# A change to a kernel

A Trainium2 kernel in raw Bass. Each change is traced through the code before it is run; then its result is given, and at the end why.

## The inputs

From the reference program:

~~~python
D_MODEL = 2048
BATCH = 1
SEQ = 256
DEPTH = 1
EPS = 1e-6
ROPE_THETA = 500000.0
GLA_HEADS = 4
GLA_DK = 128
GLA_DV = 256
GLA_LOWRANK = 16
GLA_TAU = 16.0
GLA_CHUNK = 64
NSA_HEADS = 16
NSA_GROUPS = 4
NSA_HPG = NSA_HEADS // NSA_GROUPS
NSA_DH = 128
ROPE_DIM = NSA_DH // 4
CMP_BLOCK = 32
CMP_STRIDE = 16
SLC_BLOCK = 64
SLC_TOPN = 16
WINDOW = 512
NSA_QCHUNK = 64
PEER_HEADS = 8
PEER_NKEYS = 128
PEER_EXPERTS = PEER_NKEYS * PEER_NKEYS
PEER_DKEY = 128
PEER_TOPK = 16
PEER_CHUNK = 128
NSA_Q_COLS = NSA_HEADS * NSA_DH
NSA_KV_COLS = NSA_GROUPS * NSA_DH
NSA_GATE_COLS = NSA_HEADS * 3
GLA_QK_COLS = GLA_HEADS * GLA_DK
GLA_V_COLS = GLA_HEADS * GLA_DV
MERGE_COLS = D_MODEL
IN_COLS = NSA_Q_COLS + 6 * NSA_KV_COLS + NSA_GATE_COLS + 2 * GLA_QK_COLS + 2 * GLA_V_COLS + GLA_LOWRANK + 2 * MERGE_COLS
kernel_name = "hybrid_gla_nsa_peer_block"
_drawn_inputs = setup_inputs
def setup_inputs(seed: int = 0) -> dict:
    key = jax.random.key(seed)
    ks = jax.random.split(key, 24)
    f32 = jnp.float32
    L, D = DEPTH, D_MODEL
    def nrm(k, shape, scale):
        return jax.random.normal(k, shape, f32) * scale
    offs = jax.random.randint(ks[1], (BATCH, 1), 0, 1024, dtype=jnp.int32)
    positions = offs + jnp.arange(SEQ, dtype=jnp.int32)[None, :]
    return {
        "x": nrm(ks[0], (BATCH, SEQ, D), 1.0),
        "positions": positions,
        "norm1_g": 1.0 + nrm(ks[2], (L, D), 0.02),
        "w_in": nrm(ks[3], (L, D, IN_COLS), D ** -0.5),
        "gla_w_decay": nrm(ks[4], (L, GLA_LOWRANK, GLA_QK_COLS), GLA_LOWRANK ** -0.5),
        "gla_b_decay": nrm(ks[5], (L, GLA_QK_COLS), 0.1),
        "gla_norm_g": 1.0 + nrm(ks[6], (L, GLA_DV), 0.02),
        "nsa_cmp_pos_k": nrm(ks[7], (L, CMP_BLOCK, NSA_DH), 0.02),
        "nsa_cmp_pos_v": nrm(ks[8], (L, CMP_BLOCK, NSA_DH), 0.02),
        "nsa_cmp_k_w1": nrm(ks[9], (L, CMP_BLOCK * NSA_DH, NSA_DH), (CMP_BLOCK * NSA_DH) ** -0.5),
        "nsa_cmp_k_w2": nrm(ks[10], (L, NSA_DH, NSA_DH), NSA_DH ** -0.5),
        "nsa_cmp_v_w1": nrm(ks[11], (L, CMP_BLOCK * NSA_DH, NSA_DH), (CMP_BLOCK * NSA_DH) ** -0.5),
        "nsa_cmp_v_w2": nrm(ks[12], (L, NSA_DH, NSA_DH), NSA_DH ** -0.5),
        "w_up_gla": nrm(ks[13], (L, GLA_V_COLS, D), GLA_V_COLS ** -0.5),
        "w_up_nsa": nrm(ks[14], (L, NSA_Q_COLS, D), NSA_Q_COLS ** -0.5),
        "w_out": nrm(ks[15], (L, D, D), D ** -0.5),
        "norm2_g": 1.0 + nrm(ks[16], (L, D), 0.02),
        "peer_w_q": nrm(ks[17], (L, D, PEER_HEADS * PEER_DKEY), D ** -0.5),
        "peer_sub_k1": nrm(ks[18], (L, PEER_HEADS, PEER_NKEYS, PEER_DKEY // 2), (PEER_DKEY // 2) ** -0.5),
        "peer_sub_k2": nrm(ks[19], (L, PEER_HEADS, PEER_NKEYS, PEER_DKEY // 2), (PEER_DKEY // 2) ** -0.5),
        "peer_u": nrm(ks[20], (L, PEER_EXPERTS, D), D ** -0.5),
        "peer_v": nrm(ks[21], (L, PEER_EXPERTS, D), PEER_HEADS ** -0.5),
        "final_g": 1.0 + nrm(ks[22], (D,), 0.02),
    }
def setup_inputs(seed=0):
    import zlib
    import numpy as np
    out = dict(_drawn_inputs(seed))
    spreads = {}
    factors = {'gla_norm_g': 3.463,
     'nsa_cmp_pos_k': 64.0,
     'nsa_cmp_pos_v': 18.763,
     'final_g': 8.01,
     'norm2_g': 3.212}
    for name, (base, spread) in spreads.items():
        noise = np.random.default_rng([zlib.crc32(name.encode()), seed]).standard_normal(out[name].shape)
        drawn = base * np.exp(spread * noise) if base else spread * noise
        out[name] = __import__('jax').numpy.asarray(drawn.astype(out[name].dtype))
    for name, factor in factors.items():
        out[name] = (out[name] * factor).astype(out[name].dtype)
    return out
~~~

## The kernel

This version passes the check below. Parts that the changes do not touch are left out, as marked.

~~~python
from contextlib import ExitStack
import concourse.bass as bass
import numpy as np
from concourse import mybir
F32 = mybir.dt.float32
F32R = mybir.dt.float32r
BF16 = mybir.dt.bfloat16
I32 = mybir.dt.int32
U32 = mybir.dt.uint32
ALU = mybir.AluOpType
ACT = mybir.ActivationFunctionType
AX = mybir.AxisListType
ds = bass.ds
P = 128
D = 2048
S = 256
NT = S // P
KC = D // P
NB = 512
CU = 4
UW = CU * NB
EPS = 1e-6
GLA_H, GLA_DK, GLA_DV, GLA_LR, GLA_TAU = 4, 128, 256, 16, 16.0
NSA_G, NSA_HPG, DH = 4, 4, 128
NSA_H = NSA_G * NSA_HPG
W1_SLOTS = 6
ROT = DH // 4
HALF = ROT // 2
ROPE_THETA = 500000.0
CMP_BLOCK, CMP_STRIDE = 32, 16
NCMP = (S - CMP_BLOCK) // CMP_STRIDE + 1
PEER_H, PEER_NK, PEER_DK, TOPK = 8, 128, 128, 16
SCALE = float(DH) ** -0.5
MASKED = -1e30
MASKED_MAX = -1e29
B_KCM, B_VCM, B_GQ, B_GK, B_GV, B_GR, B_KSL, B_VSL, B_KWN, B_VWN, B_NQ, B_GA, B_GB = 0, 1, 2, 3, 4, 6, 8, 9, 10, 11, 12, 16, 20
PROJ_BLOCKS = 24
A_BLOCKS = 8
UPB = KC // CU
UPG = GLA_H * GLA_DV // P // CU
U0 = PROJ_BLOCKS * UPB + 4 * (UPG + UPB) + 4 * UPB + 2 * UPB
V0 = U0 + PEER_NK
UNITS = V0 + PEER_NK
RAW = 2
SPLIT = 4
AHEAD = SPLIT - 1
LEVELS = [64, 32, 16, 8, 4, 2, 1]
NL = len(LEVELS) + 2
FIRST = 1
M_FIRST = 2
KL_POOL = 5
L128, LDIAG = len(LEVELS), len(LEVELS) + 1
ROUTES = NT * PEER_H
PICKS = PEER_H * TOPK
TB = 16
U_IT = PEER_NK // 8
I_T1, I_T2, I_T3 = 4, 8, 14
VB = 4
def hybrid_block(nc, io):
    ctx = ExitStack()
    with ctx:
        def sem(name):
            return ctx.enter_context(nc.semaphore(name))
        def place(stack, name, shape, dt=F32):
            return stack.enter_context(nc.sbuf_tensor(name, shape, dt))
        KB = 1024
        buf = {}
        def region(offset, limit, *specs):
            with ExitStack() as stack:
                if offset:
                    stack.enter_context(nc.sbuf_tensor(f"below_{specs[0][0]}", [P, offset], mybir.dt.uint8))
                size = 0
                for name, shape, *dt in specs:
                    dt = dt[0] if dt else F32
                    buf[name] = stack.enter_context(nc.sbuf_tensor(name, shape, dt))
                    size += -(-int(np.prod(shape[1:])) * (2 if dt == BF16 else 4) // 32) * 32
                assert offset + size <= limit, (specs[0][0], offset + size, limit)
        AT_W, AT_EVAC, AT_MIX, AT_YN, AT_NSA, AT_X, END = (n * KB - 192 for n in (1, 81, 89, 130, 162, 192, 208))
# ... lines 79 to 104 left out
        region(AT_EVAC, AT_MIX, ("keys", [P, PEER_H, 2 * PEER_NK]))
        region(AT_MIX, AT_MIX + 16 * KB, ("sc", [P, ROUTES, 2 * PEER_NK]))
        region(AT_NSA, AT_NSA + 8 * KB, ("qpT", [P, PEER_H, S]))
        region(AT_MIX + 16 * KB, AT_YN, ("hst", [P, 2, 4 * S]), ("hs", [P, 2, 2 * S]), ("rs_row", [P, S]), ("rt", [P, 3, ROUTES, TOPK]),
               ("gate_b", [P, TB, PEER_NK]))
        region(AT_NSA + 16 * KB, AT_X, ("rtT", [P, 3, S]), ("rt16", [P, 3, TB]),
               ("iota", [P, PEER_NK]), ("s_now", [P, 2, PEER_NK]), ("s_cut", [P, 2, PEER_NK]), ("v_top", [P, 2, TOPK]),
               ("i_top", [P, 2, TOPK], U32), ("if_top", [P, 2, TOPK]), ("cand", [P, TOPK, TOPK]), ("cand_cut", [P, TOPK, TOPK]),
               ("vals", [P, TOPK]), ("flat", [P, TOPK], U32), ("ab", [P, 2, TOPK], U32), ("abf", [P, 2, TOPK]),
               ("ones", [P, P]), ("rs_diag", [P, NT, P]), ("hot", [P, 2, TOPK, TOPK]), ("e12", [P, 2, TOPK]), ("rexp", [P, TOPK]), ("rst", [P, 4]))
        region(AT_NSA, AT_NSA + 16 * KB, ("hot1a", [P, TB, PEER_NK]), ("hot2a", [P, TB, PEER_NK]))
        region(AT_MIX, AT_MIX + 16 * KB, ("hot1b", [P, TB, PEER_NK]), ("hot2b", [P, TB, PEER_NK]))
        region(AT_EVAC, AT_MIX, ("gate_a", [P, TB, PEER_NK]))
        region(AT_MIX, AT_MIX + 16 * KB, ("h_in", [P, 2, VB, S]), ("g_tab", [P, S // TB, 2 * VB, TB]))
        region(AT_NSA, AT_NSA + 16 * KB, ("w_up", [P, 2, VB, S], F32R), ("w_low", [P, 2, VB, S], F32R))
        region(AT_YN, AT_NSA, ("out_t", [P, NT, D]))
        region(AT_MIX + 16 * KB, AT_YN, ("gf", [P, D]), ("sq_last", [P, D]))
        ident, rstd1, rstd2, stat, sq_x1, w_raw, w_hi, w_lo, evac = (buf["ident"], buf["rstd1"], buf["rstd2"], buf["stat"], buf["sq_x1"], buf["w_raw"], buf["w_hi"], buf["w_lo"], buf["evac"])
        ygT_hi, ygT_lo, ynT_hi, ynT_lo, x_nat, hT_hi, hT_lo, gates, cos_t = (buf["ygT_hi"], buf["ygT_lo"], buf["ynT_hi"], buf["ynT_lo"], buf["x_nat"], buf["hT_hi"], buf["hT_lo"], buf["gates"], buf["cos_t"])
# ... lines 124 to 127 left out
        kL, att_m, att_T, y_g, gst, qk_n, rot_n, v_n, qkT = (buf["kL"], buf["att_m"], buf["att_T"], buf["y_g"], buf["gst"], buf["qk_n"], buf["rot_n"], buf["v_n"], buf["qkT"])
        g_n, vc_n, sm, smc, mx, nmx, sums, wts, pT = (buf["g_n"], buf["vc_n"], buf["sm"], buf["smc"], buf["mx"], buf["nmx"], buf["sums"], buf["wts"], buf["pT"])
        pcT, mT_hi, mT_lo, g2, gab, qpT, keys, sc, hst = (buf["pcT"], buf["mT_hi"], buf["mT_lo"], buf["g2"], buf["gab"], buf["qpT"], buf["keys"], buf["sc"], buf["hst"])
        hs, rs_row, rt, gate_a, gate_b, rtT, rt16, iota, s_now = (buf["hs"], buf["rs_row"], buf["rt"], buf["gate_a"], buf["gate_b"], buf["rtT"], buf["rt16"], buf["iota"], buf["s_now"])
        s_cut, v_top, i_top, if_top, cand, cand_cut, vals, flat, ab = (buf["s_cut"], buf["v_top"], buf["i_top"], buf["if_top"], buf["cand"], buf["cand_cut"], buf["vals"], buf["flat"], buf["ab"])
        abf, hot, e12, rexp, rst, hot1a, hot2a, hot1b, hot2b, h_in = (buf["abf"], buf["hot"], buf["e12"], buf["rexp"], buf["rst"], buf["hot1a"], buf["hot2a"], buf["hot1b"], buf["hot2b"], buf["h_in"])
        g_tab, w_up, w_low, out_t, gf, sq_last = (buf["g_tab"], buf["w_up"], buf["w_low"], buf["out_t"], buf["gf"], buf["sq_last"])
        hots = ((hot1a, hot2a), (hot1b, hot2b))
        glr, newton, ones, rs_diag = buf["glr"], buf["newton"], buf["ones"], buf["rs_diag"]
        mrg = evac
        h2T = buf["h2T"]
        zT = kvT_c[:, 0, :, :].rearrange("p g t -> p (g t)")
        zA = kvT_c[:, 1, :, :].rearrange("p g t -> p (g t)")
        psum = ctx.enter_context(nc.psum_tensor("psum", [P, 8, NB], F32))
        hid = nc.dram_tensor("hid_scratch", [PEER_NK // 4, P, 4 * S], F32, kind="Internal").ap()
        tab = nc.dram_tensor("tab_scratch", [S // TB, P, PEER_NK, TB], F32, kind="Internal").ap()
        proj = nc.dram_tensor("proj_scratch", [PROJ_BLOCKS, P, NT, NB], F32, kind="Internal").ap()
        def sems(*names):
            return [sem(n) for n in names]
# ... lines 147 to 153 left out
        hi_done, lo_done, unit_done, evac_done = sems("hi_done", "lo_done", "unit_done", "evac_done")
# ... lines 155 to 168 left out
        x1_done, sq2, xg2_done, xt_done, x_hi, x_lo, ms2_done, sq2_done, rs2_done, h2_done = sems(
            "x1_done", "sq2", "xg2_done", "xg2_turned", "x_hi", "x_lo", "ms2_done", "sq2_done", "rs2_done", "h2_done")
        qpt_out, sc_done, sc_out, keys_in, iota_in, gf_in = sems("queryT_out", "sc_done", "sc_out", "keys_in", "iota_in", "gf_in")
        rsd_done, rs_row_done, rs_row_out, r_vals, r_exp, routed = sems(
            "rs_diag_done", "rs_row_done", "rs_row_out", "r_vals", "r_exp", "routed")
        hid_cross, hid_summed, hid_scaled, hid_gelu = sems("hid_cross", "hid_summed", "hid_scaled", "hid_gelu")
        hid_st = sems("hid_stored0", "hid_stored1")
        rt_turned, rt_out, rt16_done, hot1_done, hot2_done, tab_done, tab_out = sems(
            "rt_turned", "rt_out", "rt16_done", "hot1_done", "hot2_done", "tab_done", "tab_out")
        tab_st = sems("tab_stored0", "tab_stored1")
        v_in, prod_done, wup_done, wlow_done, acc_done = sems("v_operands_in", "prod_done", "w_up_done", "w_low_done", "acc_done")
        x2_done, fsq, fms, frs, out_done, out_st = sems("x2_done", "fsq", "fms", "frs", "out_done", "out_stored")
        block = ctx.enter_context(nc.Block())
        def wait_alone(eng, s, value):
            eng.wait_ge(s, value)
            eng.nop(nofuse=True)
        class Steps:
            def __init__(self, eng, s):
                self.eng, self.s, self.n, self.base = eng, s, 0, 0
# ... lines 188 to 216 left out
        def _(pool):
# ... lines 218 to 295 left out
            def v_load(i):
                pool.dma_start(h_in[:, :, :, :].rearrange("p a c t -> p a (c t)"),
                               hid[ds(i * 2, 2), :, :].rearrange("a p n -> p a n")).then_inc(v_in, 16)
                pool.dma_start(g_tab[:, :, :, :], tab[:, :, ds(i * 2 * VB, 2 * VB), :].rearrange("b p c t -> p b c t")).then_inc(v_in, 16)
            def hidden_scale(m, q):
                wait_alone(pool, hid_summed, m + 1)
                both = hs[:, q, :].rearrange("p (a t) -> p a t", a=2)
                pool.tensor_tensor(both, both, rs_row[:, None, :].to_broadcast([P, 2, S]), ALU.mult).then_inc(hid_scaled, 1)
            pool.wait_ge(rs_row_out, 1)
            with pool.Fori(0, I_T3 + 1) as i:
                for j in range(4):
                    hidden_scale(i * 4 + j, j % 2)
            pool.wait_ge(tab_done, S // TB)
            pool.wait_ge(hid_st[0], 16 * (I_T3 - 1))
            pool.wait_ge(hid_st[1], 16 * (I_T3 - 1))
            pool.wait_ge(tab_st[0], 16 * 10)
            pool.wait_ge(tab_st[1], 16 * 6)
            v_load(0)
            for m in range(4 * (I_T3 + 1), 4 * U_IT):
                hidden_scale(m, m % 2)
            pool.wait_ge(hid_st[0], 16 * U_IT)
            pool.wait_ge(hid_st[1], 16 * U_IT)
            pool.dma_start(gf[:, :], io["gf"].partition_broadcast(P)).then_inc(gf_in, 16)
            with pool.Fori(1, PEER_NK // (2 * VB)) as i:
                wait_alone(pool, wlow_done, i * 2)
                v_load(i)
        @block.scalar
        def _(act):
            for s in (g_sig, g_yhi, o_hi, pt_a, m_hi, x_hi):
                act.sem_inc(s, FIRST)
# ... lines 326 to 517 left out
            def route_exp(u):
                act.wait_ge(r_vals, u + 1)
                act.activation(rexp[:, :], vals[:, :], ACT.Exp, bias=rst[:, 0:1], accum_out=rst[:, 1:2]).then_inc(r_exp, 1)
            def table_out(tb, half, prior):
                act.wait_ge(tab_done, tb + 1)
                if prior is not None:
                    act.wait_ge(tab_st[half], 16 * prior)
                dst = (gate_a, gate_b)[half]
                act.activation(dst[:, :, :].rearrange("p a b -> p (a b)").rearrange("p (c t) -> p t c", t=TB),
                               psum[:, 4:8, :].rearrange("p b (t c) -> p (b t) c", c=PEER_NK), ACT.Copy).then_inc(tab_out, 1)
                act.wait_ge(tab_out, tb + 1)
                dram = tab[tb] if isinstance(tb, int) else tab[ds(tb, 1), :, :, :].rearrange("a p c t -> p (a c) t")
                act.dma_start(dram, dst[:, :, :].rearrange("p a b -> p (a b)").rearrange("p (c t) -> p c t", t=TB)).then_inc(tab_st[half], 16)
            def picks_out(t):
                act.wait_ge(rt_turned, t + 1)
                act.activation(rtT[:, :, t * P:(t + 1) * P], psum[:, 4, 0:3 * P].rearrange("p (w n) -> p w n", w=3), ACT.Copy).then_inc(rt_out, 1)
            def hidden_out(i, j):
                m, half = i * 4 + j, j // 2
                act.wait_ge(hid_scaled, m + 1)
                if j % 2 == 0 and not (isinstance(i, int) and i == 0):
                    act.wait_ge(hid_st[half], i * 16)
                o = (j % 2) * 2 * S
                act.activation(hst[:, half, o:o + 2 * S], hs[:, j % 2, :], ACT.Gelu_apprx_tanh).then_inc(hid_gelu, 1)
                if j % 2 == 1:
                    act.wait_ge(hid_gelu, m + 1)
                    dst = hid[2 * i + half] if isinstance(i, int) else hid[ds(i * 2 + half, 1), :, :].rearrange("a p n -> p (a n)")
                    act.dma_start(dst, hst[:, half, :]).then_inc(hid_st[half], 16)
            def hidden(i, routes=False, tile=None, one=False, two=False):
                for k in range(8):
# ... lines 547 to 551 left out
                    if k % 2 == 1:
                        m, j = i * 4 + k // 2, k // 2
                        act.wait_ge(unit_done, i * 8 + (U0 + k + 1))
                        if not (isinstance(i, int) and m < 2):
                            act.wait_ge(hid_gelu, m - 1)
                        act.activation(hs[:, j % 2, :].rearrange("p (a t) -> p a t", a=2), psum[:, 2 * (j % 2):2 * (j % 2) + 2, S:2 * S], ACT.Copy).then_inc(hid_cross, 1)
                        if j:
                            hidden_out(i, j - 1)
                        elif not (isinstance(i, int) and i == 0):
                            hidden_out(i - 1, 3)
                    if k == 6 and one:
                        first = isinstance(i, int) and i == I_T1
                        table_out(i - I_T1, 0, None if first else i - I_T1)
                    if k % 4 == 3 and two:
                        j, half = i - I_T2, k // 4
                        first = isinstance(i, int) and i == I_T2
                        prior = j + (I_T2 - I_T1) if half == 0 else None if first else j
                        table_out(j * 2 + (I_T2 - I_T1 + half), half, prior)
                    if k == 4 and isinstance(i, int) and i == U_IT - 1:
                        weights_upper(0, 0)
            def weights_upper(m, half):
                act.wait_ge(prod_done, m + 1)
                act.activation(w_up[:, half, :, :], h_in[:, half, :, :], ACT.Copy).then_inc(wup_done, 1)
            hidden(0, routes=True)
            with act.Fori(1, I_T1) as i:
                hidden(i, routes=True)
# ... lines 578 to 586 left out
            def experts_out(i, last=False):
                for k in range(8):
                    if not (last and k + AHEAD >= 8):
                        hi(i * 8 + (V0 + k + AHEAD), k + AHEAD)
                    if k == 0:
                        weights_upper(i * 2 + 1, 1)
                    if k == 4 and not last:
                        weights_upper(i * 2 + 2, 0)
            experts_out(0)
            with act.Fori(1, PEER_NK // 8 - 1) as i:
                experts_out(i)
            experts_out(PEER_NK // 8 - 1, True)
            for t in range(NT):
                act.wait_ge(x2_done, t + 1)
                act.activation(sq_last[:, :], x_nat[:, t, :], ACT.Square, accum_out=stat[:, t:t + 1]).then_inc(fsq, 1)
# ... lines 602 to 604 left out
        def _(pe):
# ... lines 606 to 879 left out
            def hidden(i, tile=None, one=False, two=False):
                for k in range(8):
# ... lines 882 to 887 left out
                    s = k % SPLIT
                    for c in range(KC):
                        uh, ul = w_hi[:, s, c * P:(c + 1) * P], w_lo[:, s, c * P:(c + 1) * P]
                        pe.matmul(psum[:, k % 4, :], uh, h2T[:, c, :, :].rearrange("p a t -> p (a t)"), start=c == 0, stop=False, skip_group_check=True)
                        ins = pe.matmul(psum[:, k % 4, S:2 * S], ul, h2T[:, c, 0, :], start=False, stop=c == KC - 1, skip_group_check=True)
                    ins.then_inc(unit_done, 1)
                    if k == 0 and tile is not None:
                        turn_picks(tile)
                    if k == 5 and one:
                        table(i - I_T1, 0, 0 if isinstance(i, int) and i == I_T1 else i - I_T1)
                    if k % 4 == 2 and two:
                        tb = i * 2 + (k // 4 - I_T2 - I_T1)
                        table(tb, k // 4, tb)
            def turn_picks(t):
                pe.wait_ge(routed, PEER_H * (t + 1))
                if t:
                    pe.wait_ge(tab_out, I_T2 - I_T1)
                for w in range(3):
                    ins = pe.transpose(psum[:, 4, w * P:(w + 1) * P], rt[:, w, t * PEER_H:(t + 1) * PEER_H, :].rearrange("p u k -> p (u k)"), ident[:, :])
                ins.then_inc(rt_turned, 1)
            def table(tb, half, prior):
                pe.wait_ge(hot1_done, tb + 1)
                pe.wait_ge(hot2_done, tb + 1)
                if not (isinstance(prior, int) and prior == 0):
                    pe.wait_ge(tab_out, prior)
                for j in range(TB):
                    ins = pe.matmul(psum[:, 4 + j // 4, (j % 4) * P:(j % 4 + 1) * P], hots[half][0][:, j, :], hots[half][1][:, j, :], start=True, stop=True, skip_group_check=True)
                ins.then_inc(tab_done, 1)
            pe.wait_ge(rs_row_out, 1)
            hidden(0)
# ... lines 918 to 937 left out
            def experts(i, ks=range(8)):
                for k in ks:
# ... lines 940 to 943 left out
                        pe.wait_ge(wlow_done, i * 2 + (k // VB + 1))
                    first = isinstance(i, int) and i == 0 and k == 0
                    if first:
                        pe.wait_ge(tab_out, S // TB)
                    products(k, 1, first)
                    if first:
                        pe.wait_ge(hid_summed, PEER_NK // 2)
# ... lines 951 to 957 left out
            pe.wait_ge(wlow_done, 2 * U_IT)
            for t in range(NT):
                for k in range(VB, 8):
                    ins = products(k, t, last=k == 7)
                ins.then_inc(acc_done, 1)
        @block.vector
        def _(dve):
# ... lines 965 to 1221 left out
            ROUTE = 20
# ... lines 1223 to 1252 left out
                    dve.wait_ge(r_exp, u + 1)
                    step(dve.reciprocal(rst[:, 2:3], rst[:, 1:2]))
                    dve.tensor_scalar(rt[:, 2, ds(u, 1), :].rearrange("p u k -> p (u k)"), rexp[:, :], rst[:, 2:3], None, ALU.mult).then_inc(routed, 1)
            def picks_hot(tb, half, prior, parts=range(5)):
                hot1, hot2 = hots[half]
                for part in parts:
                    if part == 0:
                        if prior is not None:
                            dve.wait_ge(hot2_done, tb)
                            dve.wait_ge(tab_done, prior)
                        dve.tensor_copy(rt16[:, :, :], rtT[:, :, ds(tb * TB, TB)]).then_inc(rt16_done, 1)
                        dve.wait_ge(rt16_done, tb + 1)
                        dve.tensor_tensor(hot1[:, :, :], iota[:, None, :].to_broadcast([P, TB, PEER_NK]),
                                          rt16[:, 0, :, None].to_broadcast([P, TB, PEER_NK]), ALU.is_equal).then_inc(hot1_done, 1)
                    else:
                        for j in range((part - 1) * TB // 4, part * TB // 4):
                            ins = dve.tensor_scalar(hot2[:, j, :], iota[:, :], rt16[:, 1, j:j + 1], rt16[:, 2, j:j + 1], ALU.is_equal, ALU.mult)
                        if part == 4:
                            ins.then_inc(hot2_done, 1)
            def weights(m, half):
                x = h_in[:, half, :, :]
                dve.tensor_tensor(x.rearrange("p c (b t) -> p c b t", t=TB), x.rearrange("p c (b t) -> p c b t", t=TB),
                                  g_tab[:, :, half * VB:(half + 1) * VB, :].rearrange("p b c t -> p c b t"), ALU.mult).then_inc(prod_done, 1)
                dve.wait_ge(wup_done, m + 1)
                dve.tensor_tensor(w_low[:, half, :, :], x, w_up[:, half, :, :].bitcast(F32), ALU.subtract).then_inc(wlow_done, 1)
            def hidden(i, routes=False, one=False, two=False):
                for k in range(8):
                    if routes:
                        route(i * 2 + k // 4, k % 4)
                    if k < 5 and one:
                        first = isinstance(i, int) and i == I_T1
                        if first and k == 0:
                            dve.wait_ge(rt_out, 1)
                        picks_hot(i - I_T1, 0, None if first else i - I_T1, [k])
                    if k % 4 == 0 and two:
                        tb = i * 2 + (k // 4 - I_T2 - I_T1)
                        first = isinstance(i, int) and i == I_T2
                        if first and k == 0:
                            dve.wait_ge(rt_out, 2)
                        picks_hot(tb, k // 4, I_T2 - I_T1 if first else tb - 1)
                    lo(i * 8 + (U0 + k + AHEAD), k + AHEAD)
                    if k % 2 == 1:
                        m = i * 4 + k // 2
                        q = k // 2 % 2
                        dve.wait_ge(hid_cross, m + 1)
                        both = hs[:, q, :].rearrange("p (a t) -> p a t", a=2)
                        dve.tensor_tensor(both, both, psum[:, 2 * q:2 * q + 2, 0:S], ALU.add).then_inc(hid_summed, 1)
                    if k == 4 and isinstance(i, int) and i == U_IT - 1:
                        dve.wait_ge(v_in, 32)
                        weights(0, 0)
# ... lines 1303 to 1328 left out
                        dve.wait_ge(unit_done, i * 8 + (V0 + 4))
                        dve.wait_ge(v_in, i * 32 + 64)
                        weights(i * 2 + 2, 0)
            experts_out(0)
            with dve.Fori(1, PEER_NK // 8 - 1) as i:
                experts_out(i)
            experts_out(PEER_NK // 8 - 1, True)
            dve.wait_ge(gf_in, 16)
            for t in range(NT):
                dve.wait_ge(acc_done, t + 1)
# ... lines 1339 to 1345 left out
ROUND = float(3 << 22)
TWO_PI = (6.28125, 0.0019350051879882812, float(2 * np.pi - 6.28125 - 0.0019350051879882812))
# ... lines 1348 to 1355 left out
    end = np.arange(NCMP) * CMP_STRIDE + CMP_BLOCK - 1
# ... lines 1357 to 1366 left out
def _layout(a):
# ... lines 1368 to 1377 left out
    keys = np.zeros((P, PEER_H, 2 * PEER_NK), np.float32)
# ... lines 1379 to 1381 left out
    return {
# ... lines 1383 to 1385 left out
        "posT": np.stack([a["nsa_cmp_pos_k"][0], a["nsa_cmp_pos_v"][0]]).transpose(2, 0, 1),
        "w1": w1.transpose(0, 1, 3, 2, 4).reshape(8, DH, CMP_BLOCK // 4, DH),
        "w2": np.stack([a["nsa_cmp_k_w2"][0], a["nsa_cmp_v_w2"][0]], axis=1),
        "gla_g": a["gla_norm_g"], "g2": a["norm2_g"], "gf": a["final_g"][None, :], "keys": keys,
    }
def kernel(**inputs):
    import concourse.bacc as bacc
# ... lines 1393 to 1396 left out
    io = {name: nc.dram_tensor(f"in_{name}", arrays[f"in_{name}"].shape, mybir.dt.from_np(arrays[f"in_{name}"].dtype), kind="ExternalInput").ap()
          for name in laid}
    io["out"] = nc.dram_tensor("out_0", (S, D), F32, kind="ExternalOutput").ap()
# ... lines 1400 to 1403 left out
~~~

## The check

Each version is built for the chip and then run in the instruction-level simulator with its race detector on. The run must end, and the outputs must be finite and agree with the reference within bounds. A version can fail by a data race, a semaphore race, a deadlock, NaN or inf, wrong values, a read of memory that it has not written, or a refusal by the build. The simulator fills memory that was never written with NaN and refuses most reads of bytes that still belong to an earlier tile. The race detector takes semaphore waits and drains, with what follows from them, as order. Queue order serves between TensorE's matmuls and transposes, except in the row-tile case below; on another engine it does not order a compute instruction's write after an earlier compute instruction's read, whatever the distance. It also counts as data races, when nothing orders them, two engines on one PSUM bank and 32-partition quadrant, reads included; two matmuls from different row tiles of one tiling mode into one bank and quadrant; and two Pool instructions in which different Q7 cores both read or both write the same 16 partitions, the cores being counted from each operand's start partition. A wait on an engine's compute instruction covers its earlier compute instructions. Most reads of SBUF or PSUM bytes last written under another tensor's name are refused, padding included.

## Change 1, to the kernel above

~~~diff
--- before.py
+++ after.py
@@ -53,8 +53,14 @@
 ROUTES = NT * PEER_H
 PICKS = PEER_H * TOPK
 TB = 16
+G = 32
+NU = S - G
+TAB0 = G // TB
+NTAB = NU // TB
+RING = 4
+GJ = PICKS * G // P
 U_IT = PEER_NK // 8
-I_T1, I_T2, I_T3 = 4, 8, 14
+I_T1, I_T2, I_T3 = 4, 8, 13
 VB = 4
 def hybrid_block(nc, io):
     ctx = ExitStack()
@@ -105,17 +111,20 @@
         region(AT_EVAC, AT_MIX, ("keys", [P, PEER_H, 2 * PEER_NK]))
         region(AT_MIX, AT_MIX + 16 * KB, ("sc", [P, ROUTES, 2 * PEER_NK]))
         region(AT_NSA, AT_NSA + 8 * KB, ("qpT", [P, PEER_H, S]))
-        region(AT_MIX + 16 * KB, AT_YN, ("hst", [P, 2, 4 * S]), ("hs", [P, 2, 2 * S]), ("rs_row", [P, S]), ("rt", [P, 3, ROUTES, TOPK]),
-               ("gate_b", [P, TB, PEER_NK]))
+        region(AT_MIX + 16 * KB, AT_MIX + 32 * KB, ("hst", [P, 2, 4 * NU]), ("hs", [P, 2, 2 * NU]), ("rs_row", [P, S]), ("rt", [P, 3, ROUTES, TOPK]))
         region(AT_NSA + 16 * KB, AT_X, ("rtT", [P, 3, S]), ("rt16", [P, 3, TB]),
                ("iota", [P, PEER_NK]), ("s_now", [P, 2, PEER_NK]), ("s_cut", [P, 2, PEER_NK]), ("v_top", [P, 2, TOPK]),
                ("i_top", [P, 2, TOPK], U32), ("if_top", [P, 2, TOPK]), ("cand", [P, TOPK, TOPK]), ("cand_cut", [P, TOPK, TOPK]),
                ("vals", [P, TOPK]), ("flat", [P, TOPK], U32), ("ab", [P, 2, TOPK], U32), ("abf", [P, 2, TOPK]),
-               ("ones", [P, P]), ("rs_diag", [P, NT, P]), ("hot", [P, 2, TOPK, TOPK]), ("e12", [P, 2, TOPK]), ("rexp", [P, TOPK]), ("rst", [P, 4]))
+               ("ones", [P, P]), ("rs_diag", [P, NT, P]), ("hot", [P, 2, TOPK, TOPK]), ("e12", [P, 2, TOPK]), ("rexp", [P, TOPK]), ("rst", [P, 4]),
+               ("gsel", [P, 3, GJ]), ("gidx_f", [P, 2, GJ]), ("gidx", [P, 2, GJ], U32), ("dots", [P, GJ]), ("hid_g", [P, GJ]), ("wts_g", [P, GJ]), ("rs_g", [P, 1]))
         region(AT_NSA, AT_NSA + 16 * KB, ("hot1a", [P, TB, PEER_NK]), ("hot2a", [P, TB, PEER_NK]))
-        region(AT_MIX, AT_MIX + 16 * KB, ("hot1b", [P, TB, PEER_NK]), ("hot2b", [P, TB, PEER_NK]))
+        region(AT_EVAC, AT_MIX, ("x_rep", [P, D]))
+        region(AT_EVAC, AT_MIX, ("y_acc", [P, D]))
+        region(AT_YN, AT_NSA, ("ring", [P, RING, D]))
+        region(AT_X - 2 * KB, AT_X, ("sel", [P, P]))
         region(AT_EVAC, AT_MIX, ("gate_a", [P, TB, PEER_NK]))
-        region(AT_MIX, AT_MIX + 16 * KB, ("h_in", [P, 2, VB, S]), ("g_tab", [P, S // TB, 2 * VB, TB]))
+        region(AT_MIX, AT_MIX + 16 * KB, ("h_in", [P, 2, VB, NU]), ("g_tab", [P, NTAB, 2 * VB, TB]))
         region(AT_NSA, AT_NSA + 16 * KB, ("w_up", [P, 2, VB, S], F32R), ("w_low", [P, 2, VB, S], F32R))
         region(AT_YN, AT_NSA, ("out_t", [P, NT, D]))
         region(AT_MIX + 16 * KB, AT_YN, ("gf", [P, D]), ("sq_last", [P, D]))
@@ -128,19 +137,21 @@
         kL, att_m, att_T, y_g, gst, qk_n, rot_n, v_n, qkT = (buf["kL"], buf["att_m"], buf["att_T"], buf["y_g"], buf["gst"], buf["qk_n"], buf["rot_n"], buf["v_n"], buf["qkT"])
         g_n, vc_n, sm, smc, mx, nmx, sums, wts, pT = (buf["g_n"], buf["vc_n"], buf["sm"], buf["smc"], buf["mx"], buf["nmx"], buf["sums"], buf["wts"], buf["pT"])
         pcT, mT_hi, mT_lo, g2, gab, qpT, keys, sc, hst = (buf["pcT"], buf["mT_hi"], buf["mT_lo"], buf["g2"], buf["gab"], buf["qpT"], buf["keys"], buf["sc"], buf["hst"])
-        hs, rs_row, rt, gate_a, gate_b, rtT, rt16, iota, s_now = (buf["hs"], buf["rs_row"], buf["rt"], buf["gate_a"], buf["gate_b"], buf["rtT"], buf["rt16"], buf["iota"], buf["s_now"])
+        hs, rs_row, rt, gate_a, rtT, rt16, iota, s_now = (buf["hs"], buf["rs_row"], buf["rt"], buf["gate_a"], buf["rtT"], buf["rt16"], buf["iota"], buf["s_now"])
         s_cut, v_top, i_top, if_top, cand, cand_cut, vals, flat, ab = (buf["s_cut"], buf["v_top"], buf["i_top"], buf["if_top"], buf["cand"], buf["cand_cut"], buf["vals"], buf["flat"], buf["ab"])
-        abf, hot, e12, rexp, rst, hot1a, hot2a, hot1b, hot2b, h_in = (buf["abf"], buf["hot"], buf["e12"], buf["rexp"], buf["rst"], buf["hot1a"], buf["hot2a"], buf["hot1b"], buf["hot2b"], buf["h_in"])
+        abf, hot, e12, rexp, rst, hot1a, hot2a, h_in = (buf["abf"], buf["hot"], buf["e12"], buf["rexp"], buf["rst"], buf["hot1a"], buf["hot2a"], buf["h_in"])
         g_tab, w_up, w_low, out_t, gf, sq_last = (buf["g_tab"], buf["w_up"], buf["w_low"], buf["out_t"], buf["gf"], buf["sq_last"])
-        hots = ((hot1a, hot2a), (hot1b, hot2b))
+        gsel, gidx_f, gidx, dots, hid_g, wts_g, rs_g = (buf["gsel"], buf["gidx_f"], buf["gidx"], buf["dots"], buf["hid_g"], buf["wts_g"], buf["rs_g"])
+        x_rep, y_acc, ring, sel = buf["x_rep"], buf["y_acc"], buf["ring"], buf["sel"]
+        hg = g2
         glr, newton, ones, rs_diag = buf["glr"], buf["newton"], buf["ones"], buf["rs_diag"]
         mrg = evac
         h2T = buf["h2T"]
         zT = kvT_c[:, 0, :, :].rearrange("p g t -> p (g t)")
         zA = kvT_c[:, 1, :, :].rearrange("p g t -> p (g t)")
         psum = ctx.enter_context(nc.psum_tensor("psum", [P, 8, NB], F32))
-        hid = nc.dram_tensor("hid_scratch", [PEER_NK // 4, P, 4 * S], F32, kind="Internal").ap()
-        tab = nc.dram_tensor("tab_scratch", [S // TB, P, PEER_NK, TB], F32, kind="Internal").ap()
+        hid = nc.dram_tensor("hid_scratch", [PEER_NK // 4, P, 4 * NU], F32, kind="Internal").ap()
+        tab = nc.dram_tensor("tab_scratch", [NTAB, P, PEER_NK, TB], F32, kind="Internal").ap()
         proj = nc.dram_tensor("proj_scratch", [PROJ_BLOCKS, P, NT, NB], F32, kind="Internal").ap()
         def sems(*names):
             return [sem(n) for n in names]
@@ -175,7 +186,11 @@
         hid_st = sems("hid_stored0", "hid_stored1")
         rt_turned, rt_out, rt16_done, hot1_done, hot2_done, tab_done, tab_out = sems(
             "rt_turned", "rt_out", "rt16_done", "hot1_done", "hot2_done", "tab_done", "tab_out")
-        tab_st = sems("tab_stored0", "tab_stored1")
+        tab_st = sem("tab_stored")
+        rep_in, hg_done, gidx_done, dots_done, hidg_done, zero_done, sel_done, y_done = sems(
+            "rep_in", "hg_done", "gidx_done", "dots_done", "hidg_done", "zero_done", "sel_done", "y_done")
+        ring_in = sems(*(f"ring_in{k}" for k in range(RING)))
+        ring_used = sem("ring_used")
         v_in, prod_done, wup_done, wlow_done, acc_done = sems("v_operands_in", "prod_done", "w_up_done", "w_low_done", "acc_done")
         x2_done, fsq, fms, frs, out_done, out_st = sems("x2_done", "fsq", "fms", "frs", "out_done", "out_stored")
         block = ctx.enter_context(nc.Block())
@@ -300,25 +315,44 @@
             def hidden_scale(m, q):
                 wait_alone(pool, hid_summed, m + 1)
                 both = hs[:, q, :].rearrange("p (a t) -> p a t", a=2)
-                pool.tensor_tensor(both, both, rs_row[:, None, :].to_broadcast([P, 2, S]), ALU.mult).then_inc(hid_scaled, 1)
+                pool.tensor_tensor(both, both, rs_row[:, None, G:S].to_broadcast([P, 2, NU]), ALU.mult).then_inc(hid_scaled, 1)
+            def gather(n):
+                j = n % GJ
+                rows = io["u_rows"] if n < GJ else io["w_units"].rearrange("a p n -> (a p) n")
+                if n >= RING:
+                    pool.wait_ge(ring_used, n - RING + 1)
+                pool.indirect_dma_start(ring[:, n % RING, :], None, rows,
+                                        bass.IndirectOffsetOnAxis(ap=gidx[:, n // GJ, j:j + 1], axis=0)).then_inc(ring_in[n % RING], 16)
+            pool.wait_ge(x1_done, 4)
+            pool.wait_ge(sc_done, 2)
+            for g in range(P // G):
+                pool.dma_start(x_rep[g * G:(g + 1) * G, :], x_nat[0:G, 0, :]).then_inc(rep_in, 16)
+            pool.wait_ge(rep_in, 16 * (P // G))
+            pool.wait_ge(xg2_done, 4)
+            pool.tensor_tensor(hg[:, :], g2[:, :], x_rep[:, :], ALU.mult).then_inc(hg_done, 1)
             pool.wait_ge(rs_row_out, 1)
             with pool.Fori(0, I_T3 + 1) as i:
                 for j in range(4):
                     hidden_scale(i * 4 + j, j % 2)
-            pool.wait_ge(tab_done, S // TB)
+            pool.wait_ge(routed, ROUTES)
             pool.wait_ge(hid_st[0], 16 * (I_T3 - 1))
             pool.wait_ge(hid_st[1], 16 * (I_T3 - 1))
-            pool.wait_ge(tab_st[0], 16 * 10)
-            pool.wait_ge(tab_st[1], 16 * 6)
+            pool.wait_ge(tab_st, 16 * NTAB)
             v_load(0)
             for m in range(4 * (I_T3 + 1), 4 * U_IT):
                 hidden_scale(m, m % 2)
             pool.wait_ge(hid_st[0], 16 * U_IT)
             pool.wait_ge(hid_st[1], 16 * U_IT)
             pool.dma_start(gf[:, :], io["gf"].partition_broadcast(P)).then_inc(gf_in, 16)
-            with pool.Fori(1, PEER_NK // (2 * VB)) as i:
-                wait_alone(pool, wlow_done, i * 2)
+            pool.wait_ge(unit_done, V0)
+            pool.wait_ge(gidx_done, 1)
+            for n in range(RING):
+                gather(n)
+            for i in range(1, PEER_NK // (2 * VB)):
+                pool.wait_ge(wlow_done, i * 2)
                 v_load(i)
+                for n in range(4 * i, 4 * i + 4):
+                    gather(n)
         @block.scalar
         def _(act):
             for s in (g_sig, g_yhi, o_hi, pt_a, m_hi, x_hi):
@@ -518,16 +552,18 @@
             def route_exp(u):
                 act.wait_ge(r_vals, u + 1)
                 act.activation(rexp[:, :], vals[:, :], ACT.Exp, bias=rst[:, 0:1], accum_out=rst[:, 1:2]).then_inc(r_exp, 1)
-            def table_out(tb, half, prior):
+            def table_out(tb):
                 act.wait_ge(tab_done, tb + 1)
-                if prior is not None:
-                    act.wait_ge(tab_st[half], 16 * prior)
-                dst = (gate_a, gate_b)[half]
+                if isinstance(tb, int) and tb == 0:
+                    act.wait_ge(hg_done, 1)
+                else:
+                    act.wait_ge(tab_st, tb * 16)
+                dst = gate_a
                 act.activation(dst[:, :, :].rearrange("p a b -> p (a b)").rearrange("p (c t) -> p t c", t=TB),
                                psum[:, 4:8, :].rearrange("p b (t c) -> p (b t) c", c=PEER_NK), ACT.Copy).then_inc(tab_out, 1)
                 act.wait_ge(tab_out, tb + 1)
                 dram = tab[tb] if isinstance(tb, int) else tab[ds(tb, 1), :, :, :].rearrange("a p c t -> p (a c) t")
-                act.dma_start(dram, dst[:, :, :].rearrange("p a b -> p (a b)").rearrange("p (c t) -> p c t", t=TB)).then_inc(tab_st[half], 16)
+                act.dma_start(dram, dst[:, :, :].rearrange("p a b -> p (a b)").rearrange("p (c t) -> p c t", t=TB)).then_inc(tab_st, 16)
             def picks_out(t):
                 act.wait_ge(rt_turned, t + 1)
                 act.activation(rtT[:, :, t * P:(t + 1) * P], psum[:, 4, 0:3 * P].rearrange("p (w n) -> p w n", w=3), ACT.Copy).then_inc(rt_out, 1)
@@ -536,8 +572,8 @@
                 act.wait_ge(hid_scaled, m + 1)
                 if j % 2 == 0 and not (isinstance(i, int) and i == 0):
                     act.wait_ge(hid_st[half], i * 16)
-                o = (j % 2) * 2 * S
-                act.activation(hst[:, half, o:o + 2 * S], hs[:, j % 2, :], ACT.Gelu_apprx_tanh).then_inc(hid_gelu, 1)
+                o = (j % 2) * 2 * NU
+                act.activation(hst[:, half, o:o + 2 * NU], hs[:, j % 2, :], ACT.Gelu_apprx_tanh).then_inc(hid_gelu, 1)
                 if j % 2 == 1:
                     act.wait_ge(hid_gelu, m + 1)
                     dst = hid[2 * i + half] if isinstance(i, int) else hid[ds(i * 2 + half, 1), :, :].rearrange("a p n -> p (a n)")
@@ -554,24 +590,20 @@
                         act.wait_ge(unit_done, i * 8 + (U0 + k + 1))
                         if not (isinstance(i, int) and m < 2):
                             act.wait_ge(hid_gelu, m - 1)
-                        act.activation(hs[:, j % 2, :].rearrange("p (a t) -> p a t", a=2), psum[:, 2 * (j % 2):2 * (j % 2) + 2, S:2 * S], ACT.Copy).then_inc(hid_cross, 1)
+                        act.activation(hs[:, j % 2, :].rearrange("p (a t) -> p a t", a=2), psum[:, 2 * (j % 2):2 * (j % 2) + 2, NU:2 * NU], ACT.Copy).then_inc(hid_cross, 1)
                         if j:
                             hidden_out(i, j - 1)
                         elif not (isinstance(i, int) and i == 0):
                             hidden_out(i - 1, 3)
                     if k == 6 and one:
-                        first = isinstance(i, int) and i == I_T1
-                        table_out(i - I_T1, 0, None if first else i - I_T1)
+                        table_out(i - I_T1)
                     if k % 4 == 3 and two:
-                        j, half = i - I_T2, k // 4
-                        first = isinstance(i, int) and i == I_T2
-                        prior = j + (I_T2 - I_T1) if half == 0 else None if first else j
-                        table_out(j * 2 + (I_T2 - I_T1 + half), half, prior)
+                        table_out(i * 2 + (k // 4 - I_T2 - I_T1))
                     if k == 4 and isinstance(i, int) and i == U_IT - 1:
                         weights_upper(0, 0)
             def weights_upper(m, half):
                 act.wait_ge(prod_done, m + 1)
-                act.activation(w_up[:, half, :, :], h_in[:, half, :, :], ACT.Copy).then_inc(wup_done, 1)
+                act.activation(w_up[:, half, :, G:S], h_in[:, half, :, :], ACT.Copy).then_inc(wup_done, 1)
             hidden(0, routes=True)
             with act.Fori(1, I_T1) as i:
                 hidden(i, routes=True)
@@ -593,9 +625,13 @@
                     if k == 4 and not last:
                         weights_upper(i * 2 + 2, 0)
             experts_out(0)
-            with act.Fori(1, PEER_NK // 8 - 1) as i:
+            with act.Fori(1, U_IT // 2) as i:
                 experts_out(i)
-            experts_out(PEER_NK // 8 - 1, True)
+            act.wait_ge(dots_done, 1)
+            act.activation(hid_g[:, :], dots[:, :], ACT.Gelu_apprx_tanh, scale=rs_g[:, 0:1]).then_inc(hidg_done, 1)
+            with act.Fori(U_IT // 2, U_IT - 1) as i:
+                experts_out(i)
+            experts_out(U_IT - 1, True)
             for t in range(NT):
                 act.wait_ge(x2_done, t + 1)
                 act.activation(sq_last[:, :], x_nat[:, t, :], ACT.Square, accum_out=stat[:, t:t + 1]).then_inc(fsq, 1)
@@ -888,16 +924,15 @@
                     s = k % SPLIT
                     for c in range(KC):
                         uh, ul = w_hi[:, s, c * P:(c + 1) * P], w_lo[:, s, c * P:(c + 1) * P]
-                        pe.matmul(psum[:, k % 4, :], uh, h2T[:, c, :, :].rearrange("p a t -> p (a t)"), start=c == 0, stop=False, skip_group_check=True)
-                        ins = pe.matmul(psum[:, k % 4, S:2 * S], ul, h2T[:, c, 0, :], start=False, stop=c == KC - 1, skip_group_check=True)
+                        pe.matmul(psum[:, k % 4, 0:2 * NU].rearrange("p (a t) -> p a t", a=2), uh, h2T[:, c, :, G:S], start=c == 0, stop=False, skip_group_check=True)
+                        ins = pe.matmul(psum[:, k % 4, NU:2 * NU], ul, h2T[:, c, 0, G:S], start=False, stop=c == KC - 1, skip_group_check=True)
                     ins.then_inc(unit_done, 1)
                     if k == 0 and tile is not None:
                         turn_picks(tile)
                     if k == 5 and one:
-                        table(i - I_T1, 0, 0 if isinstance(i, int) and i == I_T1 else i - I_T1)
+                        table(i - I_T1)
                     if k % 4 == 2 and two:
-                        tb = i * 2 + (k // 4 - I_T2 - I_T1)
-                        table(tb, k // 4, tb)
+                        table(i * 2 + (k // 4 - I_T2 - I_T1))
             def turn_picks(t):
                 pe.wait_ge(routed, PEER_H * (t + 1))
                 if t:
@@ -905,13 +940,13 @@
                 for w in range(3):
                     ins = pe.transpose(psum[:, 4, w * P:(w + 1) * P], rt[:, w, t * PEER_H:(t + 1) * PEER_H, :].rearrange("p u k -> p (u k)"), ident[:, :])
                 ins.then_inc(rt_turned, 1)
-            def table(tb, half, prior):
+            def table(tb):
                 pe.wait_ge(hot1_done, tb + 1)
                 pe.wait_ge(hot2_done, tb + 1)
-                if not (isinstance(prior, int) and prior == 0):
-                    pe.wait_ge(tab_out, prior)
+                if not (isinstance(tb, int) and tb == 0):
+                    pe.wait_ge(tab_out, tb)
                 for j in range(TB):
-                    ins = pe.matmul(psum[:, 4 + j // 4, (j % 4) * P:(j % 4 + 1) * P], hots[half][0][:, j, :], hots[half][1][:, j, :], start=True, stop=True, skip_group_check=True)
+                    ins = pe.matmul(psum[:, 4 + j // 4, (j % 4) * P:(j % 4 + 1) * P], hot1a[:, j, :], hot2a[:, j, :], start=True, stop=True, skip_group_check=True)
                 ins.then_inc(tab_done, 1)
             pe.wait_ge(rs_row_out, 1)
             hidden(0)
@@ -944,7 +979,8 @@
                         pe.wait_ge(wlow_done, i * 2 + (k // VB + 1))
                     first = isinstance(i, int) and i == 0 and k == 0
                     if first:
-                        pe.wait_ge(tab_out, S // TB)
+                        pe.wait_ge(tab_out, NTAB)
+                        pe.wait_ge(zero_done, 2)
                     products(k, 1, first)
                     if first:
                         pe.wait_ge(hid_summed, PEER_NK // 2)
@@ -958,7 +994,12 @@
             pe.wait_ge(wlow_done, 2 * U_IT)
             for t in range(NT):
                 for k in range(VB, 8):
-                    ins = products(k, t, last=k == 7)
+                    ins = products(k, t, last=t == 1 and k == 7)
+                if t == 0:
+                    pe.wait_ge(y_done, 1)
+                    pe.wait_ge(sel_done, 2)
+                    for q in range(4):
+                        ins = pe.matmul(psum[:, q, :], sel[:, :], y_acc[:, q * NB:(q + 1) * NB], start=False, stop=True, skip_group_check=True)
                 ins.then_inc(acc_done, 1)
         @block.vector
         def _(dve):
@@ -1253,14 +1294,14 @@
                     dve.wait_ge(r_exp, u + 1)
                     step(dve.reciprocal(rst[:, 2:3], rst[:, 1:2]))
                     dve.tensor_scalar(rt[:, 2, ds(u, 1), :].rearrange("p u k -> p (u k)"), rexp[:, :], rst[:, 2:3], None, ALU.mult).then_inc(routed, 1)
-            def picks_hot(tb, half, prior, parts=range(5)):
-                hot1, hot2 = hots[half]
+            def picks_hot(tb, parts=range(5)):
+                hot1, hot2 = hot1a, hot2a
                 for part in parts:
                     if part == 0:
-                        if prior is not None:
+                        if not (isinstance(tb, int) and tb == 0):
                             dve.wait_ge(hot2_done, tb)
-                            dve.wait_ge(tab_done, prior)
-                        dve.tensor_copy(rt16[:, :, :], rtT[:, :, ds(tb * TB, TB)]).then_inc(rt16_done, 1)
+                            dve.wait_ge(tab_done, tb)
+                        dve.tensor_copy(rt16[:, :, :], rtT[:, :, ds(tb * TB + G, TB)]).then_inc(rt16_done, 1)
                         dve.wait_ge(rt16_done, tb + 1)
                         dve.tensor_tensor(hot1[:, :, :], iota[:, None, :].to_broadcast([P, TB, PEER_NK]),
                                           rt16[:, 0, :, None].to_broadcast([P, TB, PEER_NK]), ALU.is_equal).then_inc(hot1_done, 1)
@@ -1269,12 +1310,52 @@
                             ins = dve.tensor_scalar(hot2[:, j, :], iota[:, :], rt16[:, 1, j:j + 1], rt16[:, 2, j:j + 1], ALU.is_equal, ALU.mult)
                         if part == 4:
                             ins.then_inc(hot2_done, 1)
+            def gather_rows():
+                dve.wait_ge(routed, ROUTES)
+                for g in range(P // G):
+                    p = slice(g * G, (g + 1) * G)
+                    dve.tensor_copy(gsel[p, :, :], rt[0:G, :, 2 * g:2 * g + 2, :].rearrange("p w u k -> p w (u k)"))
+                    ins = dve.tensor_copy(rs_g[p, :], rstd2[0:G, 0:1])
+                step(ins)
+                dve.scalar_tensor_tensor(gidx_f[:, 0, :], gsel[:, 0, :], float(PEER_NK), gsel[:, 1, :], ALU.mult, ALU.add)
+                step(dve.scalar_tensor_tensor(gidx_f[:, 1, :], gsel[:, 1, :], float(PEER_NK), gsel[:, 0, :], ALU.mult, ALU.add))
+                step(dve.tensor_scalar(gidx_f[:, 1, :], gidx_f[:, 1, :], float(V0 * P), None, ALU.add))
+                dve.tensor_copy(gidx[:, :, :], gidx_f[:, :, :]).then_inc(gidx_done, 1)
+                dve.wait_ge(tab_done, NTAB)
+                dve.memset(w_up[:, :, :, 0:G], 0.0).then_inc(zero_done, 1)
+                dve.memset(w_low[:, :, :, 0:G], 0.0).then_inc(zero_done, 1)
+                dve.memset(sel[:, :], 0.0).then_inc(sel_done, 1)
+                dve.wait_ge(sel_done, 1)
+                dve.tensor_reduce(sel[:, 0:G], ident[:, :].rearrange("p (g c) -> p c g", c=G), AX.X, ALU.add).then_inc(sel_done, 1)
+            def gathered(n):
+                j, slot = n % GJ, n % RING
+                dve.wait_ge(ring_in[slot], 16 * (n // RING + 1))
+                if n == 0:
+                    dve.wait_ge(hg_done, 1)
+                if n == GJ:
+                    dve.wait_ge(hidg_done, 1)
+                    step(dve.tensor_tensor(wts_g[:, :], hid_g[:, :], gsel[:, 2, :], ALU.mult))
+                    dve.wait_ge(tab_st, 16 * NTAB)
+                if n < GJ:
+                    ins = dve.tensor_tensor_reduce(ring[:, slot, :], ring[:, slot, :], hg[:, :], 1.0, 0.0, ALU.mult, ALU.add, dots[:, j:j + 1])
+                    ins.then_inc(ring_used, 1)
+                    if j == GJ - 1:
+                        dve.wait_ge(ring_used, GJ)
+                        dve.sem_inc(dots_done, 1)
+                elif j == 0:
+                    dve.tensor_scalar(y_acc[:, :], ring[:, slot, :], wts_g[:, 0:1], None, ALU.mult).then_inc(ring_used, 1)
+                else:
+                    dve.wait_ge(ring_used, n)
+                    dve.scalar_tensor_tensor(y_acc[:, :], ring[:, slot, :], wts_g[:, j:j + 1], y_acc[:, :], ALU.mult, ALU.add).then_inc(ring_used, 1)
+                    if j == GJ - 1:
+                        dve.wait_ge(ring_used, 2 * GJ)
+                        dve.sem_inc(y_done, 1)
             def weights(m, half):
                 x = h_in[:, half, :, :]
                 dve.tensor_tensor(x.rearrange("p c (b t) -> p c b t", t=TB), x.rearrange("p c (b t) -> p c b t", t=TB),
                                   g_tab[:, :, half * VB:(half + 1) * VB, :].rearrange("p b c t -> p c b t"), ALU.mult).then_inc(prod_done, 1)
                 dve.wait_ge(wup_done, m + 1)
-                dve.tensor_tensor(w_low[:, half, :, :], x, w_up[:, half, :, :].bitcast(F32), ALU.subtract).then_inc(wlow_done, 1)
+                dve.tensor_tensor(w_low[:, half, :, G:S], x, w_up[:, half, :, G:S].bitcast(F32), ALU.subtract).then_inc(wlow_done, 1)
             def hidden(i, routes=False, one=False, two=False):
                 for k in range(8):
                     if routes:
@@ -1283,20 +1364,22 @@
                         first = isinstance(i, int) and i == I_T1
                         if first and k == 0:
                             dve.wait_ge(rt_out, 1)
-                        picks_hot(i - I_T1, 0, None if first else i - I_T1, [k])
+                        picks_hot(i - I_T1, [k])
                     if k % 4 == 0 and two:
                         tb = i * 2 + (k // 4 - I_T2 - I_T1)
                         first = isinstance(i, int) and i == I_T2
                         if first and k == 0:
                             dve.wait_ge(rt_out, 2)
-                        picks_hot(tb, k // 4, I_T2 - I_T1 if first else tb - 1)
+                        picks_hot(tb)
                     lo(i * 8 + (U0 + k + AHEAD), k + AHEAD)
                     if k % 2 == 1:
                         m = i * 4 + k // 2
                         q = k // 2 % 2
                         dve.wait_ge(hid_cross, m + 1)
                         both = hs[:, q, :].rearrange("p (a t) -> p a t", a=2)
-                        dve.tensor_tensor(both, both, psum[:, 2 * q:2 * q + 2, 0:S], ALU.add).then_inc(hid_summed, 1)
+                        dve.tensor_tensor(both, both, psum[:, 2 * q:2 * q + 2, 0:NU], ALU.add).then_inc(hid_summed, 1)
+                    if k == 0 and isinstance(i, int) and i == I_T3:
+                        gather_rows()
                     if k == 4 and isinstance(i, int) and i == U_IT - 1:
                         dve.wait_ge(v_in, 32)
                         weights(0, 0)
@@ -1329,10 +1412,10 @@
                         dve.wait_ge(unit_done, i * 8 + (V0 + 4))
                         dve.wait_ge(v_in, i * 32 + 64)
                         weights(i * 2 + 2, 0)
-            experts_out(0)
-            with dve.Fori(1, PEER_NK // 8 - 1) as i:
-                experts_out(i)
-            experts_out(PEER_NK // 8 - 1, True)
+                    if k % 2 == 1:
+                        gathered(4 * i + k // 2)
+            for i in range(U_IT):
+                experts_out(i, i == U_IT - 1)
             dve.wait_ge(gf_in, 16)
             for t in range(NT):
                 dve.wait_ge(acc_done, t + 1)
@@ -1386,7 +1469,7 @@
         "posT": np.stack([a["nsa_cmp_pos_k"][0], a["nsa_cmp_pos_v"][0]]).transpose(2, 0, 1),
         "w1": w1.transpose(0, 1, 3, 2, 4).reshape(8, DH, CMP_BLOCK // 4, DH),
         "w2": np.stack([a["nsa_cmp_k_w2"][0], a["nsa_cmp_v_w2"][0]], axis=1),
-        "gla_g": a["gla_norm_g"], "g2": a["norm2_g"], "gf": a["final_g"][None, :], "keys": keys,
+        "gla_g": a["gla_norm_g"], "u_rows": a["peer_u"][0], "g2": a["norm2_g"], "gf": a["final_g"][None, :], "keys": keys,
     }
 def kernel(**inputs):
     import concourse.bacc as bacc
~~~

### Trace

1. Hunks in order.
 - Constants: G=32, NU=224, TAB0, NTAB=14, RING=4, GJ=32; I_T3 goes from 14 to 13.
 - Regions: `hst`, `hs`, `h_in` and `g_tab` narrow to NU. `gate_b`, `hot1b` and `hot2b` go. `gsel`, `gidx_f`, `gidx`, `dots`, `hid_g`, `wts_g` and `rs_g` join the routing region. `x_rep`, `y_acc`, `ring` and `sel` are new.
 - Names: `hg = g2`; scratch `hid` and `tab` shrink.
 - Semaphores: one `tab_st`; `rep_in`, `hg_done`, `gidx_done`, `dots_done`, `hidg_done`, `zero_done`, `sel_done`, `y_done`, `ring_in[4]` and `ring_used` are new.
 - Pool: builds `x_rep` and `hg`, issues 64 indirect gathers, unrolls the `v_load` loop.
 - Activation: `table_out` uses one buffer; `hid_g` comes from `dots` in mid-loop.
 - TensorE: the hidden matmuls skip 32 tokens; tables use one buffer; `sel` times `y_acc` adds into banks 0 to 3.
 - Vector: `picks_hot` starts at token G; `gather_rows` and `gathered` are new.
 - Host: `u_rows` is laid out.

2. Table counts. With `one`, i=4..7 gives tb 0..3. With `two`, tb = 2i + k//4 - 12: i=8 gives 4 and 5, i=10 gives 8 and 9, i=12 gives 12 and 13. That is 14 tables, equal to NTAB, and tokens 32..255 through `ds(tb * TB + G, TB)`. Does single buffering deadlock? Vector fills `hot` for tb after `dve.wait_ge(tab_done, tb)`; TensorE waits `tab_out >= tb`; Activation waits `tab_st >= 16*tb`. Each points to the preceding table, so the chain moves forward. `gather_rows` at i=13 waits `tab_done >= 14`, which TensorE reaches at i=12, k=6. Closed.

3. Gather counts. Pool issues n=0..3, then 4i..4i+3 for i=1..15, 64 in all. Gather 4 waits `ring_used >= 1`, given by `gathered(0)` in `experts_out(0)`. Gather 7 waits for 4, given at i=0, k=7. Gather 63 waits for 60, given by `gathered(59)` at i=14, k=7. `v_load(1)` comes before gathers 4..7 and needs `wlow_done >= 2`; gathers 0..3 are already issued by then. `gathered(31)` sets `dots_done` at i=7; Activation meets that wait after its i=7 trip and sets `hidg_done`, which Vector needs at i=8. `ring_in[slot]` has one DMA in flight, since each reuse waits for `ring_used`. No cycle is seen here.

4. Indices. GJ = 128*32/128 = 32. Partition 32g+c holds token c with heads 2g and 2g+1, from `rt[0:G, :, 2 * g:2 * g + 2, :]`. The u row is e1*128+e2. The v row is V0*128 + e2*128 + e1, matching a V unit indexed by e2 with e1 on the partitions, as the tables give (hot1 stationary, hot2 moving). All values are below 2^24, so fp32 is exact there, which is the Vector integer limit in the Trainium skill (VectorE: DVE Perf Modes). `sel[p, c]` is 1 where p mod 32 = c, so the product folds four partition groups onto tokens 0..31. The arithmetic is right if the bytes are.

5. Space of the routing region, starting at AT_NSA+16 KiB with limit AT_X. AT_NSA is 162 KiB and AT_X is 192 KiB (both less 192 bytes), so 14336 bytes are available. Running ends: rtT 3072, rt16 3264, iota 3776, s_now 4800, s_cut 5824, v_top 5952, i_top 6080, if_top 6208, cand 7232, cand_cut 8256, vals 8320, flat 8384, ab 8512, abf 8640, ones 9152, rs_diag 10176, hot 12224, e12 12352, rexp 12416, rst 12448, gsel 12832, gidx_f 13088, gidx 13344, dots 13472, hid_g 13600, wts_g 13728, rs_g 13760. The region fits, and its assertion passes.

6. Where does `sel` lie? `region(AT_X - 2 * KB, AT_X, ("sel", [P, P]))` starts at 14336-2048 = 12288 in the same coordinates and takes 512 bytes, 12288..12800. That covers the end of `e12`, all of `rexp` and `rst`, and `gsel` from 12448 to 12800. The weights plane `gsel[:, 2, :]` is at 12704..12832, so 24 of its 32 columns lie beneath `sel`. The `region` function checks only the limit of its own list and has no test against other regions.

7. Are those bytes dead when `sel` is written? `gather_rows` writes `gsel`, forms `gidx`, then runs `dve.memset(sel[:, :], 0.0)` and the `tensor_reduce` into `sel[:, 0:G]`. Planes 0 and 1 of `gsel` are finished by then. Plane 2 is not: `gathered(GJ)` later runs `step(dve.tensor_tensor(wts_g[:, :], hid_g[:, :], gsel[:, 2, :], ALU.mult))`. The order is fixed: `gather_rows` is at hidden i=13, `gathered(32)` at `experts_out(8)`. Nothing rewrites `gsel` in between. The read therefore meets bytes last written as `sel`, which the check refuses. Without that refusal the values would be the zeros of `sel` columns 104..127, and most gathered weights would vanish.

8. Could a race come earlier at the same place? The memset overwrites bytes that `scalar_tensor_tensor` reads from `gsel`; both index computations precede a `step`, whose wait covers earlier Vector instructions, taking `step` as a completion wait (its body is left out). `rst` and `rexp` were last read before the final `routed` increment, which `dve.wait_ge(routed, ROUTES)` covers. The memset is ordered.

9. Remaining places. `x_rep` over `keys` waits `sc_done >= 2`; the producers are in lines left out. `gate_a` over `x_rep` waits `hg_done` at tb 0. `y_acc` over `gate_a` follows `dve.wait_ge(tab_st, 16 * NTAB)`. `ring` waits `unit_done >= V0`, the end of the U units. The life of `g2` after its old use depends on a region left out. The zero columns of `w_up` and `w_low` are written after `tab_done >= NTAB`, and TensorE waits `zero_done >= 2`. The fp32 matmul of `sel` into banks 0 to 3 uses start=False, so it adds to the open sums. The argument order of `tensor_tensor_reduce` cannot be checked from the page.

10. Weighing. The one certain fault on every schedule is the overlap of `sel` with `gsel`. It is met in the run at `gathered(32)`, the first read of `gsel[:, 2, :]` after the memset. The unseen lines offer only possibilities. The forecast is a refused read of bytes that now belong to another tensor; plain wrong values come second.

Verdict before the run: it reads memory that it has not written, or goes out of bounds (chance of passing: 4 in 100).

### Result

The version was refused by the build.

~~~text
AssertionError: memset: ap has dtype dt.float32r, which MEMSET cannot write (the compiler back end fails NEFF generation with NCC_IXCG864, an ISA check); memset a float32 bitcast of the access pattern instead, ap.bitcast(dt.float32), which fills it with the constant's float32 bits (a float32r matmul truncates the low 12 mantissa bits of whatever the tile holds)
  line 1004, in hybrid_block: @block.vector
  line 1403, in _: hidden(i)
  line 1382, in hidden: gather_rows()
  line 1325, in gather_rows: dve.memset(w_up[:, :, :, 0:G], 0.0).then_inc(zero_done, 1)
~~~

## Trying a fix

The message refuses `dve.memset(w_up[:, :, :, 0:G], 0.0)` because MEMSET cannot write dt.float32r. The region line declares both `w_up` and `w_low` as `F32R`. Change 1 added the two memsets in `gather_rows` to clear the columns of the 32 skipped tokens, since `h_in` now fills only `G:S`. The build stops at the first; the second has the same dtype and would stop it next. A repair can memset zeros to the same bytes through a float32 view, as `weights` already reads `w_up` with `.bitcast(F32)`. The tiles must stay `F32R` for the matmuls. Behind this lies the separate fault of trace steps 6 and 7: `sel` covers `gsel[:, 2, :]`. The routing list ends at 13760 of 14336 bytes, so the 512 bytes of `sel` fit in the last half KiB, at 13824, touching no other routing tensor.

~~~diff
--- before.py
+++ after.py
@@ -123,5 +123,5 @@
         region(AT_EVAC, AT_MIX, ("y_acc", [P, D]))
         region(AT_YN, AT_NSA, ("ring", [P, RING, D]))
-        region(AT_X - 2 * KB, AT_X, ("sel", [P, P]))
+        region(AT_X - KB // 2, AT_X, ("sel", [P, P]))
         region(AT_EVAC, AT_MIX, ("gate_a", [P, TB, PEER_NK]))
         region(AT_MIX, AT_MIX + 16 * KB, ("h_in", [P, 2, VB, NU]), ("g_tab", [P, NTAB, 2 * VB, TB]))
@@ -1323,6 +1323,6 @@
                 dve.tensor_copy(gidx[:, :, :], gidx_f[:, :, :]).then_inc(gidx_done, 1)
                 dve.wait_ge(tab_done, NTAB)
-                dve.memset(w_up[:, :, :, 0:G], 0.0).then_inc(zero_done, 1)
-                dve.memset(w_low[:, :, :, 0:G], 0.0).then_inc(zero_done, 1)
+                dve.memset(w_up[:, :, :, 0:G].bitcast(F32), 0.0).then_inc(zero_done, 1)
+                dve.memset(w_low[:, :, :, 0:G].bitcast(F32), 0.0).then_inc(zero_done, 1)
                 dve.memset(sel[:, :], 0.0).then_inc(sel_done, 1)
                 dve.wait_ge(sel_done, 1)
~~~

The float32 views cover the same columns, and zero has the same bits in either dtype, so both memsets should build with counts and order unchanged. `sel` now occupies 13824..14336, exactly up to the limit, so `gsel` keeps its weights until `gathered(32)`. The risk is what the early refusal hid: the arguments of `tensor_tensor_reduce`, the indirect gathers, and the lives of `g2`, `keys` and the bytes beneath `ring`, which rest on left-out lines. These make the outcome roughly even. Chance of passing: 46 in 100.

The patched version passed the check.

The pass confirms that the float32 views build and that the moved `sel` checks clean. The patch cures the build fault, adds no order and gives up nothing; it was not run on a chip. No run tested the `sel` hunk alone, so its need is not proven by a run. "`sel` covers `gsel[:, 2, :]`" is too wide: it covered 24 of the 32 columns. Appending `sel` to the routing list after `rs_g` would also fit, at 13760 to 14272; that was not run.

## Why change 1 failed

The rule comes from the message: MEMSET may not write an access pattern of dtype float32r, and a slice keeps the dtype of its tensor. Before the change no printed memset touched these tensors. An activation filled `w_up[:, half, :, :]` and a `tensor_tensor` filled `w_low[:, half, :, :]`, each over all tokens, so no columns needed clearing. The truncation that the message describes leaves 0.0 unchanged.

On a chip. The build refuses this version, so no program exists and nothing reaches a chip.

The trace in hindsight. Step 9 went wrong. It took "The zero columns of `w_up` and `w_low`" and checked only their order, through `tab_done` and `zero_done`. That MEMSET may write the operand's dtype was assumed. The `F32R` in the `region` line shows the dtype, and `w_up[:, half, :, G:S].bitcast(F32)` in `weights` shows that a view keeps float32r until it is bitcast. With the MEMSET rule known, that settles the result before any run.

Step 10 called the overlap of `sel` with `gsel` the one certain fault, which was false: the build stops before any read happens.

The arithmetic of steps 5 to 7 recounts correctly. That second fault stands in the printed code, but its effect was not run. The patched version does not have it: `sel` lies at 13824 to 14336, clear of `rs_g`, which ends at 13760.

To carry over. When a change adds a memset, look up the declared dtype of the tensor behind the slice: a memset of a float32r access pattern is refused at build, and a memset of its float32 bitcast writes the same bytes. The rule is about MEMSET; the activation and the `tensor_tensor` in this kernel write float32r tensors directly. Put such operand checks ahead of faults that need a run to appear.
